# A change to a kernel

A Trainium2 kernel in Tile. Each change is traced through the code before it is run; then its result is given, and at the end why.

## The inputs

From the reference program:

~~~python
D_MODEL = 1024
BATCH = 1
SEQ = 1024
DEPTH = 2
DEC_BATCH = 1
DEC_SEQ = 32
PAST_LEN = 256
CHUNK = 64
N_A = DEPTH // 2
N_B = DEPTH - N_A
POOL_WINDOWS = (2, 4, 8, 16)
POOL_GROUP = D_MODEL // 8
POOL_WIDTH = 4 * POOL_GROUP
POOL_HIST = max(POOL_WINDOWS) - 1
N_DIFF_HEADS = 4
DIFF_HEAD_DIM = D_MODEL // 16
DIFF_V_DIM = 2 * DIFF_HEAD_DIM
DIFF_Q_WIDTH = N_DIFF_HEADS * 2 * DIFF_HEAD_DIM
DIFF_OUT_WIDTH = N_DIFF_HEADS * DIFF_V_DIM
N_MEM = 256
N_MEM_HEADS = 4
MEM_HEAD_DIM = D_MODEL // 8
MEM_WIDTH = N_MEM_HEADS * MEM_HEAD_DIM
MIX_IN = POOL_WIDTH + MEM_WIDTH
MIX_OUT = POOL_WIDTH + MEM_WIDTH
D_FF = 4 * D_MODEL
Q_BLOCK = 128
EPS = 1e-6
kernel_name = "yoco_pool_diffattn_streaming_step"
_drawn_inputs = setup_inputs
def setup_inputs(seed: int = 0) -> dict:
    key = jax.random.key(seed)
    ks = iter(jax.random.split(key, 32))
    f32 = jnp.float32
    nrm = lambda shape, s=1.0: jax.random.normal(next(ks), shape, f32) * s
    gain = lambda shape: 1.0 + 0.05 * jax.random.normal(next(ks), shape, f32)
    return {
        "x_prompt": nrm((BATCH, SEQ, D_MODEL)),
        "x_sample": nrm((DEC_BATCH, DEC_SEQ, D_MODEL)),
        "mem_prompt": nrm((BATCH, N_MEM, D_MODEL)),
        "cache_k": nrm((DEC_BATCH, PAST_LEN, N_DIFF_HEADS, DIFF_V_DIM)),
        "cache_v": nrm((DEC_BATCH, PAST_LEN, N_DIFF_HEADS, DIFF_V_DIM)),
        "cache_mem_k": nrm((DEPTH, DEC_BATCH, N_MEM, N_MEM_HEADS, MEM_HEAD_DIM)),
        "cache_mem_v": nrm((DEPTH, DEC_BATCH, N_MEM, N_MEM_HEADS, MEM_HEAD_DIM)),
        "state_pool": nrm((N_A, DEC_BATCH, POOL_HIST, POOL_WIDTH)),
        "g_attn": gain((DEPTH, D_MODEL)),
        "w_in": nrm((DEPTH, D_MODEL, MIX_IN), D_MODEL ** -0.5),
        "w_out": nrm((DEPTH, MIX_OUT, D_MODEL), MIX_OUT ** -0.5),
        "g_mem": gain((DEPTH, D_MODEL)),
        "w_mem_kv": nrm((DEPTH, D_MODEL, 2 * MEM_WIDTH), D_MODEL ** -0.5),
        "g_ffn": gain((DEPTH, D_MODEL)),
        "w_ff1": nrm((DEPTH, D_MODEL, D_FF), D_MODEL ** -0.5),
        "w_ff2": nrm((DEPTH, D_FF, D_MODEL), D_FF ** -0.5),
        "w_pool": nrm((N_A, 4, POOL_GROUP, POOL_GROUP), POOL_GROUP ** -0.5),
        "pool_scale": gain((N_A, POOL_WIDTH)),
        "lambda_qk": nrm((N_B, 4, DIFF_HEAD_DIM), 0.1),
        "g_subln": gain((N_B, DIFF_V_DIM)),
        "g_kv": gain((D_MODEL,)),
        "w_kv": nrm((D_MODEL, 2 * N_DIFF_HEADS * DIFF_V_DIM), D_MODEL ** -0.5),
        "g_final": gain((D_MODEL,)),
    }
def setup_inputs(seed=0):
    import zlib
    import numpy as np
    out = dict(_drawn_inputs(seed))
    spreads = {}
    factors = {'g_subln': 4.257}
    for name, (base, spread) in spreads.items():
        noise = np.random.default_rng([zlib.crc32(name.encode()), seed]).standard_normal(out[name].shape)
        drawn = base * np.exp(spread * noise) if base else spread * noise
        out[name] = __import__('jax').numpy.asarray(drawn.astype(out[name].dtype))
    for name, factor in factors.items():
        out[name] = (out[name] * factor).astype(out[name].dtype)
    return out
~~~

## The kernel

This version passes the check below. Parts that the changes do not touch are left out, as marked.

~~~python
import math
from contextlib import ExitStack
import numpy as np
import concourse.bass as bass
import concourse.tile as tile
from concourse import mybir
F32 = mybir.dt.float32
F32R = mybir.dt.float32r
AF = mybir.ActivationFunctionType
ALU = mybir.AluOpType
AX = mybir.AxisListType
D = 1024
SEQ = 1024
NS = 32
NT = SEQ + NS
GW = 352
# ... lines 17 to 19 left out
EPS = 1e-6
LAM_INIT = 0.8 - 0.6 * math.exp(-0.3)
SLOPES = [2.0 ** (-2 * (h + 1)) for h in range(4)]
SC_MEM = 128.0 ** -0.5
SC_DIFF = 64.0 ** -0.5
NB = 16
NW = 8
NRAW = 6
NWB = 14
# ... lines 29 to 34 stand in the diff
class Kern:
    def __init__(self, ctx, tc, t):
        self.ctx, self.tc, self.nc, self.t = ctx, tc, tc.nc, t
    def mm3(self, ps, ah, al, bh, bl, first, last, more=False):
        mm = self.nc.tensor.matmul
        mm(ps, lhsT=ah, rhs=bh, start=first, stop=False, skip_group_check=more)
        mm(ps, lhsT=ah, rhs=bl, start=False, stop=False, skip_group_check=more)
        self.last_mm = mm(ps, lhsT=al, rhs=bh, start=False, stop=last, skip_group_check=more)
    def split(self, hi, lo, src, lo_eng=None):
        self.nc.scalar.copy(hi, src)
        (lo_eng or self.nc.vector).tensor_tensor(lo, src, hi.bitcast(F32), ALU.subtract)
# ... lines 46 to 70 left out
    def raw_tile(self, src):
        raw = self.wpool.tile([128, 4, 128], F32, tag="wraw", name="wraw", bufs=NRAW)
        self.nc.sync.dma_start(raw.rearrange("p a b -> p (a b)"), src)
        return raw
    def weight_load(self):
        if self.wstop:
            return
        w = next(self.wlist, None)
        if w is None:
            self.wstop = True
# ... lines 81 to 89 stand in the diff
    def weight_split(self):
        nc = self.nc
        if not self.wraw:
            self.weight_load()
        if not self.wraw:
            return
        raws, gcol, eng = self.wraw.pop(0)
        if gcol is not None:
            for a, raw in enumerate(raws):
                g = self.gains[:, gcol + 4 * a:gcol + 4 * a + 4].unsqueeze(2).broadcast_to([128, 4, 128])
                nc.gpsimd.tensor_tensor(raw, raw, g, ALU.mult)
        self.wready.append([self.part(raw, eng) for raw in raws])
    def weight(self):
        while len(self.wready) < 1 + self.ahead:
            n = len(self.wready)
            self.weight_split()
            if len(self.wready) == n:
                break
        return self.wready.pop(0)
    def dense(self, ps, W, g, turn=False):
        steps = self.g_dense(ps, W, g)
        with self.tc.issue_after(self.last_mm.ins) if turn else ExitStack():
            next(steps)
        for _ in steps:
            pass
    def g_dense(self, ps, W, g, chunks=range(C)):
        for c in chunks:
            hi, lo = W[c // 4]
            self.mm3(ps, hi[:, c % 4, :], lo[:, c % 4, :], self.xh[g][:, c, :], self.xl[g][:, c, :],
# ... lines 119 to 122 left out
    def stile(self):
        return self.xtile() if self.xbanks else self.sctile()[:, :512]
    def xtile(self):
        return self.psum.tile([128, 512], F32, tag="xb", name="xb", bufs=4)
    def banks(self, xbanks):
# ... lines 128 to 131 left out
        self.psum_pool = self.tc.tile_pool(name=f"ps{self.n_pools}", bufs=1, space=bass.MemoryType.PSUM, reuse_waits="tile")
        self.psum = self.psum_pool.__enter__()
    def mmtile(self):
        return self.psum.tile([128, 512], F32, tag="mm", name="mm", bufs=2)
# ... lines 136 to 139 left out
    def alloc_x(self, g):
        h = self.xpool.tile([128, C, GW], F32R, tag=f"xh{g}", name=f"xh{g}")
        l = self.xpool.tile([128, C, GW], F32R, tag=f"xl{g}", name=f"xl{g}")
        self.xh[g], self.xl[g] = h, l
    def after(self, tiles, fn):
        self.pend.append([tiles, fn])
    def tick(self):
        due = [x for x in self.pend if x[0] <= 1]
        self.pend = [[n - 1, fn] for n, fn in self.pend if n > 1]
        for _, fn in due:
            fn()
    def sumsq_add(self, acc, x, first, pool, N=GW, tag="sq", eng=None):
        nc = self.nc
        if first:
# ... lines 154 to 157 left out
        (eng or nc.vector).tensor_tensor(acc, acc, sq, ALU.add)
    def rstd(self, acc, n, r, pool=None, tile=None, out=False):
# ... lines 160 to 162 left out
        acc = acc if isinstance(acc, list) else [acc]
        for i, part in enumerate(acc):
            nc.tensor.matmul(ps, lhsT=self.ones, rhs=part, start=i == 0, stop=i == len(acc) - 1)
        y = (pool or self.base).tile([128, N], F32, tag="rs_y", name="rs_y", bufs=1)
# ... lines 167 to 169 left out
        nc.vector.scalar_tensor_tensor(r, ps, n * EPS, r, ALU.add, ALU.mult)
        nc.vector.tensor_scalar(r, r, -0.5 / n, 1.5, ALU.mult, ALU.add)
        nc.vector.tensor_tensor(ps if out else r, r, y, ALU.mult)
        return ps
    def new_rs(self, g):
        self.rs[g] = self.xpool.tile([128, GW], F32, tag=f"rs{g}", name=f"rs{g}")
        return self.rs[g]
    def take(self, x, g, c, gcol=None, pool=(1, 3, 5)):
        h, lo = self.xh[g][:, c, :], self.xl[g][:, c, :]
        if gcol is None:
            self.split(h, lo, x, self.nc.gpsimd if c in pool else self.nc.vector)
            return
        gain = self.gains[:, gcol + c:gcol + c + 1]
        self.nc.scalar.mul(h, x, gain)
        self.nc.vector.scalar_tensor_tensor(lo, x, gain, h.bitcast(F32), ALU.mult, ALU.subtract)
    def setup(self):
        nc, t, ctx, tc = self.nc, self.t, self.ctx, self.tc
        self.done = set()
        self.pu, self.pend, self.last_exp, self.last_add = {}, [], None, None
        self.wlist, self.wraw, self.wready, self.ahead, self.wstop = self.weights(), [], [], 1, False
# ... lines 190 to 196 stand in the diff
        self.gains = b.tile([128, 69], F32, name="gains")
        self.ones = b.tile([128, 128], F32, name="ones")
        nc.vector.memset(self.ones, 1.0)
        self.epsc = b.tile([128, 1], F32, name="epsc")
        nc.vector.memset(self.epsc, EPS)
        self.kscr = [[self.dram.tile([128, 256], F32, name=f"kscr{l}{h}") for h in range(4)] for l in range(2)]
        self.vscr = [[self.dram.tile([128, 2, 128], F32, name=f"vscr{l}{h}") for h in range(4)] for l in range(2)]
        self.oscr = [[self.dram.tile([128, NT], F32, name=f"oscr{l}{c}") for c in range(8)] for l in range(2)]
        self.xscr = [self.dram.tile([128, C, GW], F32, name=f"xscr{g}") for g in range(NG)]
    def setup_late(self, b):
# ... lines 207 to 210 left out
        self.claim(b, (("os", 512, 2),))
# ... lines 212 to 224 left out
        nc.vector.tensor_reduce(sm, pr, AX.X, ALU.add)
# ... lines 226 to 228 left out
        nc.vector.tensor_scalar(self.lam, ex[:, 0:1], ex[:, 1:2], LAM_INIT, ALU.subtract, ALU.add)
# ... lines 230 to 234 left out
    def mem_rstd(self, p):
        self.mr = p.tile([128, 256], F32, tag="mr", name="mr")
        acc = p.tile([128, 256], F32, tag="mks", name="macc", bufs=2)
        for c in range(C):
            self.sumsq_add(acc, self.mx[:, c, :], c == 0, p, 256, "mvs", self.nc.gpsimd)
        self.rstd(acc, D, self.mr)
    def mem_gain(self, l, p):
        for _ in self.mem_gains(l, p):
            pass
# ... lines 244 to 257 left out
    def mem_kv(self, l, j, p):
        nc, t = self.nc, self.t
        W = self.weight()
        ps = self.dntile()[:, :256]
        for c in range(C):
            hi, lo = W[c // 4]
            self.mm3(ps, hi[:, c % 4, :], lo[:, c % 4, :], self.mh[:, c, :], self.ml[:, c, :], c == 0, c == C - 1)
# ... lines 265 to 273 left out
    def mem_v(self, l, j, s, p):
# ... lines 275 to 278 left out
        s2 = p.tile([128, 2, 128], F32, tag="mvs", name="mvs", bufs=2)
        nc.scalar.copy(s2.rearrange("p a b -> p (a b)"), pt)
        nc.sync.dma_start(t["mem_v"][l, j - 4], s2)
        nc.sync.dma_start(self.vscr[l][j - 4], s2)
    def mem_project(self, l, h, p, out, qs, gate=()):
        nc = self.nc
        W = self.weight()
# ... lines 286 to 288 left out
        for g in range(NG):
            ps = self.dntile()[:, :GW]
            yield from self.g_dense(ps, W, g)
            qf = p.tile([128, GW], F32, tag="qf", name="qf", bufs=2)
            nc.vector.tensor_tensor(qf, ps, self.rs[g], ALU.mult)
            for a, lo, hi in ((0, 0, 512), (1, 512, SEQ)):
                lo, hi = max(lo, g * GW), min(hi, (g + 1) * GW)
                if lo < hi:
                    s = slice(lo - 512 * a, hi - 512 * a)
                    self.split(q[a][:, 0, s], q[a][:, 1, s], qf[:, lo - g * GW:hi - g * GW], nc.gpsimd)
# ... lines 299 to 301 left out
    def mem_load_kv(self, l, h, p):
# ... lines 303 to 307 left out
        self.split(k[:, 0], k[:, 1], kr)
        vr = p.tile([128, 2, 128], F32, tag="mkr", name="mvr", bufs=1)
        nc.sync.dma_start(vr, self.vscr[l][h])
        self.split(v[:, 0], v[:, 1], vr)
        return k, v
    def mem_scores(self, p, kv, q, key):
# ... lines 314 to 326 left out
        self.done.add(key)
        yield 0.33
    def mem_values(self, l, h, half, p, kv, pr):
# ... lines 330 to 332 left out
        for a in range(2):
# ... lines 334 to 337 left out
            ph = p.tile([128, 512], F32R, tag="aTh", name="aTh", bufs=2)
            pl = p.tile([128, 512], F32R, tag="aTl", name="aTl", bufs=2)
            self.split(ph, pl, pt)
            parts.append((ph, pl))
            yield 0.6
        po = self.mmtile()
        for a in range(2):
            self.mm3(po, v[:, 0, a], v[:, 1, a], parts[a][0], parts[a][1], a == 0, a == 1)
            yield 0.65
        if h < 3:
            o = p.tile([128, 512], F32, tag="os", name="mo", bufs=2)
            nc.scalar.copy(o, po)
            nc.sync.dma_start(self.oscr[l][4 + h][:, 512 * half:512 * half + 512], o)
            self.done.add(("o", l, h, half))
            return
        for g in range(NG):
            a, b = max(512 * half, g * GW), min(512 * half + 512, (g + 1) * GW)
            if a < b:
                s = slice(a - g * GW, b - g * GW)
                self.split(self.xh[g][:, C - 1, s], self.xl[g][:, C - 1, s], po[:, a - 512 * half:b - 512 * half])
    def mem_sample(self, l, p, qs):
# ... lines 359 to 365 left out
        self.done.add(("m", l, "s"))
# ... lines 367 to 375 left out
        nc.scalar.copy(aT, pt)
        yield from self.wait(2)
        po = self.mmtile()[:, :128]
        for h in range(4):
            for a in range(2):
                b = 128 * a + NS * h
                nc.tensor.matmul(po[:, NS * h:NS * h + NS], lhsT=vc[:, h, a, :], rhs=aT[:, b:b + NS],
                                 start=a == 0, stop=a == 1)
        o = p.tile([128, 4, NS], F32, tag="os", name="oss", bufs=2)
        nc.scalar.copy(o.rearrange("p a b -> p (a b)"), po)
# ... lines 386 to 388 left out
        self.split(self.xh[2][:, C - 1, s], self.xl[2][:, C - 1, s], o[:, 3, :])
        self.done.add(("o", l, "s"))
        yield 0.6
    def mem_unit(self, l, p, fill, qq, sample):
        for h in range(4):
# ... lines 394 to 397 left out
            if h == 3:
                self.need(fill, self.done, ("x", l))
# ... lines 400 to 404 left out
    def until(self, key):
        while key not in self.done:
            yield None
    def wait(self, w):
        while w > 0:
            yield 1.0
            w -= 1.0
    def drive(self, units, fill, ratio):
        self.queue, self.side, self.round = [], [], 0
        for unit in units:
            while self.step(unit, fill, ratio):
                pass
        idle = iter(())
        while self.queue or self.side:
            self.step(idle, fill, ratio)
    def step(self, unit, fill, ratio):
        w = next(unit, None)
        alive = w is not None
        owed = w or 0.0
        while self.queue and self.queue[0][0] <= self.round:
            t = next(self.queue[0][1], None)
            if t is None:
                self.queue.pop(0)
# ... lines 428 to 430 left out
        for x in list(self.side):
            t = next(x, None)
# ... lines 433 to 438 left out
        while owed > 0:
            t = next(fill, -1.0)
# ... lines 441 to 444 left out
    def weave(self, main, other):
        for i, w in enumerate(main):
# ... lines 447 to 449 left out
        for _ in other:
# ... lines 451 to 457 left out
        while k not in where:
            t = next(fill, 0.0)
            assert t is not None or k in where
    def softmax(self, p, sc, P, n, W, scale, tag="pA3"):
# ... lines 462 to 489 left out
    def pool_project(self, g, p):
        W = self.weight()
# ... lines 492 to 495 left out
    def pool_diff(self, g, p, U, out):
# ... lines 497 to 503 left out
        for k in range(g + 1):
            lo, sh = (2 << k) - 1, 1 << k
# ... lines 506 to 521 left out
        for lo, hi in ((0, 512), (512, SEQ)):
# ... lines 523 to 537 left out
    def mix0(self, U, mp):
        nc, t = self.nc, self.t
        with self.tc.tile_pool(name="att0", bufs=1, reuse_waits="tile") as p:
# ... lines 541 to 553 left out
    def claim(self, p, tags):
        for tag, n, bufs in tags:
            p.tile([128, n], F32, tag=tag, name=tag, bufs=bufs)
# ... lines 557 to 586 left out
    def diff_project(self, h, p, out, smp):
        nc, t = self.nc, self.t
        W = self.weight()
# ... lines 590 to 595 left out
        W = self.weight()
# ... lines 597 to 604 left out
        W = self.weight()
        Q = []
        for g in range(NG):
# ... lines 608 to 611 left out
            lo, end = g * GW, min((g + 1) * GW, SEQ)
            if h:
                yield from self.until(("s", h - 1, (end - 1) // 256))
            while lo < end:
                n = lo // 256
                hi = min(end, 256 * (n + 1))
# ... lines 618 to 621 left out
                for c in range(2):
                    b = slice(64 * c, 64 * c + 64)
                    self.split(q[b, c, 0, s], q[b, c, 1, s], qf[b, lo - g * GW:hi - g * GW], nc.gpsimd)
                lo = hi
                if hi == 256 * (n + 1):
# ... lines 627 to 633 left out
    def diff_keys(self, h, d, p, smp):
# ... lines 635 to 638 left out
        for a in range(4):
            s = slice(256 * a, 256 * a + 256)
            nc.scalar.copy(KS[0:64, 0, s], kst[0:64, s])
            nc.scalar.copy(KS[64:128, 1, s], kst[64:128, s])
# ... lines 643 to 646 left out
    def diff_vals(self, h, d, p, smp):
# ... lines 648 to 651 left out
        for b in range(2):
# ... lines 653 to 656 left out
            self.split(V[:, 0, 4 * b:4 * b + 4, :].rearrange("p a b -> p (a b)"),
# ... lines 658 to 661 left out
        nc.scalar.copy(smp["v"][:, h, :], pt[:NS, :128])
        self.done.add(("v", h))
        yield 0.3
    def combine(self, p, P, W, p0, p1, r0, lr1):
        nc = self.nc
        nc.scalar.mul(p1[:P, :W], p1[:P, :W], lr1)
        nc.vector.scalar_tensor_tensor(p0[:P, :W], p0[:P, :W], r0, p1[:P, :W], ALU.mult, ALU.subtract)
    def diff_scores(self, h, pair, p, d, A):
# ... lines 670 to 673 left out
        for i in (2 * pair, 2 * pair + 1):
# ... lines 675 to 678 left out
            for c in range(2):
# ... lines 680 to 691 left out
                if c:
                    pr = p.tile([128, Wk], F32, tag="p1", name="pr", bufs=1)
# ... lines 694 to 705 left out
            A.append(prs[0])
            if i % 2:
                self.done.add(("s", h, pair))
            yield 0.33 * (pair + 1)
    def diff_values(self, h, pair, p, d, A):
# ... lines 711 to 713 left out
        po = None
        for kk in range(0, nk + 2, 2):
            if kk:
                if po is None:
                    po = self.mmtile()[:, :256]
                for a in range(2):
                    k = kk - 2 + a
                    self.mm3(po, V[:, 0, k, :], V[:, 1, k, :], ah[:, 256 * a:256 * a + 256],
                             al[:, 256 * a:256 * a + 256], k == 0, k == nk - 1)
            if kk < nk:
                pt = self.mmtile()
                for a in range(2):
                    for i in range(2):
                        k = 128 * (kk + a)
                        nc.tensor.transpose(pt[:, 256 * a + 128 * i:256 * a + 128 * i + 128], A[i][:, k:k + 128],
# ... lines 729 to 731 left out
                self.split(ah, al, pt)
                yield 0.9
        of = p.tile([128, 256], F32, tag="of", name="of", bufs=2)
        nc.scalar.copy(of, po)
# ... lines 736 to 748 left out
    def diff_sample(self, p, smp):
# ... lines 750 to 764 left out
        nc.vector.tensor_tensor(sb.rearrange("p (a b) -> p a b", a=2),
                                sc.rearrange("p (a b) -> p a b", a=2)[:, :, :288],
                                self.dists.unsqueeze(1).broadcast_to([128, 2, 288]), ALU.add)
# ... lines 768 to 776 left out
        nc.scalar.copy(aT[:, :256], pt[:, :256])
        nc.scalar.copy(aT[:NS, 256:], pt[:NS, 256:384])
        yield from self.wait(2)
        po = self.mmtile()[:, :128]
        for h in range(4):
            o = po[:, NS * h:NS * h + NS]
# ... lines 783 to 787 left out
        of = p.tile([128, 128], F32, tag="of", name="ofs", bufs=2)
        nc.scalar.copy(of, po)
# ... lines 790 to 794 left out
    def diff_unit(self, p, fill, dd, smp):
        for h in range(4):
# ... lines 797 to 802 left out
            for pair in range(4):
                A = []
                yield from self.backlog(2)
                yield from self.diff_scores(h, pair, p, d, A)
                self.later(3, self.diff_values(h, pair, p, d, A))
        self.side.append(self.diff_sample(p, smp))
    def mix1(self):
        self.nq, self.nmk = 4, 1
        with self.tc.tile_pool(name="attd", bufs=1, reuse_waits="tile") as self.pd, \
                self.tc.tile_pool(name="att1", bufs=1, reuse_waits="tile") as p:
            dd, qq = {}, {}
            self.qp = p
            self.claim(self.pd, (("kst", NT, 1), ("vst", NT, 1), ("ks", 2 * SEQ, 1), ("v", 2 * SEQ, 1), ("pA2", 768, 2),
                                 ("std", 8, 4), ("pad", 672, 1)))
            self.claim(p, (("q", 1024, self.nq), ("qf", GW, 2), ("st", 16, 4), ("pA3", 1024, 2), ("aTh", 512, 2),
                           ("aTl", 512, 2), ("mkr", 256, 1), ("mk", 512, 1), ("pad", 128, 1)))
            self.setup_late(p)
            self.claim(p, (("mv", 512, 1), ("p1", 1024, 1), ("rs_y", 256, 1), ("rs_r", 256, 1), ("sq", 256, 1),
# ... lines 821 to 836 left out
    def new_x(self, l):
        for g in range(NG):
            self.alloc_x(g)
        self.done.add(("x", l))
    def open_tiles(self, l):
        W = self.W = {}
        self.open = []
        for c in range(C - 1):
# ... lines 845 to 848 left out
            if c < 3:
                W[c] = self.weight()
        places = [(0, 0), (0, 1), (0, 2), (1, 0), (1, 1), (1, 2)]
        for n, (g, j) in enumerate(places):
# ... lines 853 to 857 left out
            yield from self.g_dense(ps, W[j], g, range(C - 1))
    def head(self, l, c):
        for g in range(NG):
            o = self.wpool.tile([128, 512], F32, tag="wraw", name="o", bufs=NRAW)[:, :GW]
            self.nc.sync.dma_start(o, self.oscr[l][c][:, g * GW:(g + 1) * GW])
            self.take(o, g, c, pool=())
    def tail(self, l):
        nc, t = self.nc, self.t
        xin = t["xT"] if l == 0 else self.xscr
        with self.tc.tile_pool(name=f"s{l}", bufs=1, reuse_waits="tile") as sp, \
                self.tc.tile_pool(name=f"ff{l}", bufs=1, reuse_waits="tile") as p:
            self.claim(sp, tuple((f"s{g}", C * GW, 1) for g in range(NG)))
            x = [p.tile([128, C, GW], F32, name=f"x{g}") for g in range(NG)]
            acc = [self.sum_tile(p, g) for g in range(NG)]
            self.claim(p, (("sq", GW, 2),))
            for g in range(NG):
# ... lines 874 to 885 stand in the diff
    def bank(self):
        self.turn += 1
        return (self.mmtile, self.mmtile, self.dntile, self.dntile)[self.turn % 4]()[:, :GW]
    def project(self, l, sp, p, po, x, acc):
        nc = self.nc
        self.turn = -1
# ... lines 892 to 898 stand in the diff
                pass
            added(g, j, ps)
# ... lines 901 to 908 stand in the diff
                self.dense(ps, W[j], g, True)
                added(g, j, ps)
# ... lines 911 to 929 stand in the diff
        return out
    def operand(self, name, pool, tag):
        self.X[name] = pool.tile([128, 2, 4, GW], F32R, tag=tag, name=name)
    def put(self, name, s, src, pool=False):
        self.split(self.X[name][:, 0, s, :], self.X[name][:, 1, s, :], src[:, s, :], self.nc.gpsimd if pool else None)
    def normed(self, l, g, x, half, po):
        out = po.tile([128, 4, GW], F32, tag="xf", name="xf", bufs=4)
        for c in range(0, 4, 2):
            for i in (c, c + 1):
                self.norm(l, g, x, 4 * half + i, out[:, i, :])
            yield out, slice(c, c + 2)
    def operands0(self, l, sp, po, x, acc):
        self.rs[0] = self.rstd(acc, D, self.new_rs(0), out=True)
        self.X, self.x0 = {}, []
        for half, name in enumerate(("B11", "B21")):
            self.operand(name, sp, f"s{half}")
            for out, s in self.normed(l, 0, x, half, po):
# ... lines 947 to 985 stand in the diff
            at = STEPS * (b + 1) + LAG
            self.plan_weights("r", b, at, (-14, -12, -5, -4), (2, 4, 11, 10), (
                ("A11", -7), ("A12", -4), ("S2", 9), ("S3", 13), ("S1", 14), ("S4", 17), ("A21", 24), ("A22", 26)))
# ... lines 989 to 1002 stand in the diff
                self.pos()
                if self.at > STEPS + LAG:
                    next(second, None)
        for _ in second:
            pass
# ... lines 1008 to 1014 stand in the diff
    def job(self, at, fn):
        self.jobs.append((at, fn))
    def pos(self):
        self.at += 1
        while self.jobs and self.jobs[0][0] <= self.at:
            self.jobs.pop(0)[1]()
    def block(self, kind, b, k):
        u, i = (k % 2, k // 2) if kind == "a" else (k // 2, k % 2)
        src = self.t["w_ff1" if kind == "a" else "w_ff2"][32 * self.l + 2 * b + i]
        self.raws[kind, b, k] = self.raw_tile(src[:, 512 * u:512 * u + 512])
    def plan_weights(self, kind, b, at, loads, sums, parts):
        nc = self.nc
        S = {}
        def raw(k):
            return self.raws[kind, b, k]
        def add(k):
            S[k] = S[2] if k == 4 else self.ph.tile([128, 4, 128], F32, tag="ws", name="ws", bufs=3)
            x, y, op = ((2, 3, ALU.add), (1, 0, ALU.subtract), (0, 2, ALU.subtract), (1, 2, ALU.subtract))[k - 1]
            x = S[1] if k == 2 else raw(x)
            y = S[2] if k == 4 else raw(y)
            nc.vector.tensor_tensor(S[k], x, y, op)
# ... lines 1036 to 1047 stand in the diff
            self.job(at + o, lambda k=k: add(k + 1))
        for k, o in parts:
            self.job(at + o, lambda k=k: part(k))
    def low(self, kind, k):
        return self.nc.vector
    def role(self, k, b=0):
# ... lines 1054 to 1060 stand in the diff
        h = h or self.role(k, b)
        self.nc.scalar.activation(h, src, AF.Relu)
        self.nc.scalar.activation(h, h, AF.Square)
        self.H[b][k] = h
    def steps(self, ps, b, a, x, first=True, last=True, more=False):
        hi, lo = self.A["a", b, a]
        for c in range(4):
            if isinstance(x, int):
                bh, bl = self.xh[2][:, 4 * x + c, :], self.xl[2][:, 4 * x + c, :]
            else:
                bh, bl = self.X[x][:, 0, c, :], self.X[x][:, 1, c, :]
            self.mm3(ps, hi[:, c, :], lo[:, c, :], bh, bl, first and c == 0, last and c == 3, more)
            yield
    def onto(self, ps, b, a, x):
        yield from self.steps(ps, b, a, x, first=False, more=True)
    def plain(self, ps, b, i):
        for n in (0, 1) if i == 1 else (1, 0):
            yield from self.steps(ps, b, f"A{i}{n + 1}", n, n == i - 1, n != i - 1)
        self.hidden(b, f"G{i}", ps)
    def copy(self, k, ps):
        out = self.role(k)
        self.nc.scalar.copy(out, ps)
        return out
    def sum_of(self, b, k, x, ps):
        h = self.role(k)
        self.nc.vector.tensor_tensor(h, x, ps, ALU.add)
        self.hidden(b, k, h, h)
    def ff1(self, b):
        u, z = self.D[b % 2], self.D[1 - b % 2]
        self.H[b] = {}
        yield from self.steps(u, b, "A11", "B11")
        p1 = self.copy("p1", u)
        yield from self.plain(z, b, 1)
        yield from self.onto(u, b, "S2", "T2")
        u2 = self.copy("u2", u)
        yield from self.steps(z, b, "A12", "B21")
        self.sum_of(b, "B11", p1, z)
        yield from self.onto(u, b, "S3", "T3")
        u3 = self.copy("u3", u)
        yield from self.steps(z, b, "S1", "T1")
        self.sum_of(b, "B22", u3, z)
        yield from self.onto(u, b, "A22", "T4")
        self.hidden(b, "B21", u)
        yield from self.onto(z, b, "S4", "B22")
# ... lines 1105 to 1137 stand in the diff
        self.H[b][k, "p"] = hi, lo
    def plan_hidden(self, b, at):
        def sub(out, a, c):
            h = self.H[b]
            h[out] = self.role(out)
            self.nc.gpsimd.tensor_tensor(h[out], h[a], h[c], ALU.subtract)
        for k, o in (("B11", -7), ("G1", -3), ("G2", -2), ("B22", 4), ("B21", 5), ("T2", 9), ("T1", 13), ("T3", 14),
                     ("T4", 33)):
            self.job(at + o, lambda k=k: self.hidden_part(b, k))
        for o, out, a, c in ((-27, "T1", "B12", "B11"), (-25, "T2", "B22", "T1"), (-23, "T3", "B22", "B12"),
                             (2, "T4", "B21", "T2")):
            self.job(at + o, lambda out=out, a=a, c=c: sub(out, a, c))
    def ff2_pair(self, b, x):
        nc = self.nc
        H = self.H[b]
        X = [self.xtile()[:, :GW] for _ in range(4)]
        def add(g, j, u, ps):
            xj = x[g][:, j + 4 * u, :]
            nc.vector.tensor_tensor(xj, xj, ps, ALU.add)
        def product(ps, a, k, j, first=True, last=True, more=False):
            hi, lo = self.A["r", b, a]
            self.mm3(ps, hi[:, j, :], lo[:, j, :], *H[k, "p"], first, last, more)
        def chain(a, k, j, g, u, first=False):
            product(X[j], a, k, j, first, True, not first)
            yield
            add(g, j, u, X[j])
        def plain(u, a1, a2, j):
            ps = self.mmtile()[:, :GW]
            product(ps, a1, "G1", j, True, False)
            yield
            product(ps, a2, "G2", j, False, True)
            yield
            add(2, j, u, ps)
        for j in range(4):
            yield from chain("A11", "B11", j, 0, 0, True)
        for j in range(4):
            yield from plain(0, "A11", "A12", j)
        for j in range(4):
            ps = self.mmtile()[:, :GW]
            product(ps, "A12", "B21", j)
            yield
            add(0, j, 0, ps)
        for j in range(4):
            yield from chain("S2", "T2", j, 1, 0)
        Y = {}
        for n, j in ((1, 0), (0, 0), (1, 1), (0, 1), (2, 0), (0, 2), (2, 1), (1, 2), (0, 3), (1, 3), (2, 2), (2, 3)):
            if n == 0:
                yield from chain("S3", "T3", j, 1, 1)
                continue
            if n == 1:
                Y[j] = self.mmtile()[:, :GW]
                product(Y[j], "S1", "T1", j)
            else:
                product(Y[j], "S4", "B22", j, False, True, True)
            yield
            add(1, j, 2 - n, Y[j])
        for j in range(4):
            yield from plain(1, "A21", "A22", j)
        for j in range(4):
            yield from chain("A22", "T4", j, 0, 1)
    def plan_last(self, sp):
        place = []
        def late(k):
            n = len(place) % 4
            t = sp.tile([128, 4, 2, GW], F32R, tag=f"s{len(place) // 4}", name="h2") if n == 0 else place[-1]
            place.append(t)
            self.hidden_part(NB - 1, k, t[:, n])
        at = STEPS * (NB - 1)
        for k, o in (("B11", 12), ("B22", 14), ("B21", 16), ("B12", 18), ("G1", 19), ("G2", 20)):
            self.job(at + o, lambda k=k: self.hidden_part(NWB, k))
        for k, o in (("G1", 15), ("B11", 22), ("B22", 30), ("B21", 34), ("B12", 39), ("G2", 46)):
            self.job(at + o, lambda k=k: late(k))
        n = 0
        for u in range(2):
            for b in range(NWB, NB):
                for i in range(2):
                    self.job(at + 18 + 2 * n, lambda b=b, k=2 * u + i: self.block("r", b, k))
                    self.job(at + 28 + 2 * n, lambda b=b, k=2 * u + i: self.row(b, k))
                    n += 1
    def row(self, b, k):
        self.A["r", b, k] = self.part(self.raws["r", b, k], self.low("r", k))
    def ff2_last(self, l, p, x):
        nc = self.nc
        acc = [self.sum_tile(p, g) for g in range(NG)]
        rows = [(b, i) for b in range(NWB, NB) for i in range(2)]
        for g in ORDER:
            if l == 0:
                self.alloc_x(g)
            for j in range(8):
                ps = (self.dntile if j % 2 else self.mmtile)()[:, :GW]
                for n, (b, i) in enumerate(rows):
                    k = f"G{i + 1}" if g == 2 else f"B{i + 1}{g + 1}"
                    hi, lo = self.A["r", b, 2 * (j // 4) + i]
                    self.mm3(ps, hi[:, j % 4, :], lo[:, j % 4, :], *self.H[b][k, "p"], n == 0, n == len(rows) - 1)
                self.tick()
                xj = x[g][:, j, :]
                nc.vector.tensor_tensor(xj, xj, ps, ALU.add)
                if l and g == ORDER[-1] and j == 7:
                    sq = p.tile([128, GW], F32, tag="sq", name="sq", bufs=2)
                    nc.scalar.activation(sq, xj, AF.Square)
                    acc[g] = [acc[g], sq]
                else:
                    self.sumsq_add(acc[g], xj, j == 0, p)
                if l == 0:
                    self.take(xj, g, j, pool=())
                else:
                    k = GFIN + j
                    nc.scalar.mul(xj, xj, self.gains[:, k:k + 1])
            if l == 0:
                nc.sync.dma_start(self.xscr[g], x[g])
            if l == 0 or g != ORDER[-1]:
                self.after(2 if g == ORDER[-1] else 4, lambda g=g: self.finish(l, g, p, x[g], acc[g]))
            else:
                self.finish(l, g, p, x[g], acc[g])
            if g == ORDER[0]:
                self.weight_split()
                self.weight_load()
    def finish(self, l, g, p, x, acc):
        nc = self.nc
        r = self.new_rs(g)
        self.rstd(acc, D, r)
# ... lines 1259 to 1263 left out
    def x_dma(self, g, xg, first=0):
        nc, t = self.nc, self.t
        for a in range(first, 4):
            nc.sync.dma_start(xg[:, 2 * a:2 * a + 2], t["xT"][g, :, 2 * a:2 * a + 2])
    def x_sums(self, g, xg, p):
        acc = p.tile([128, GW], F32, tag="acc", name=f"acc{g}", bufs=3)
        for c in range(C):
            self.sumsq_add(acc, xg[:, c, :], c == 0, p)
        return acc
    def warm(self, p, n):
# ... lines 1274 to 1276 left out
        for _ in range(n):
            self.nc.tensor.matmul(ps, lhsT=w[:, :128], rhs=w, start=True, stop=True)
    def start(self, U):
        nc, t, tc = self.nc, self.t, self.tc
        with tc.tile_pool(name="pre", bufs=1, reuse_waits="tile") as pre:
            x = [pre.tile([128, C, GW], F32, name=f"x{g}") for g in reversed(range(NG))][::-1]
            W = [[], []]
            raws = []
            src = next(self.wlist)[0]
            for a in range(2):
                raw = self.wpool.tile([128, 4, 128], F32, tag="wraw", name="wraw", bufs=NRAW)
                nc.scalar.dma_start(raw.rearrange("p a b -> p (a b)"), src[:, 512 * a:512 * a + 512])
                raws.append(raw)
# ... lines 1290 to 1299 left out
            self.ident = self.base.tile([128, 128], F32, name="ident")
# ... lines 1301 to 1303 left out
            for a in range(2):
                W[0].append(self.part(raws[a], nc.vector))
# ... lines 1306 to 1308 left out
            W[1] = self.wready.pop(0)
            banks = [[self.dntile(), self.mmtile()] for _ in range(2)]
            sc = self.sctile()
            banks.append([sc[:, :512], sc[:, 512:]])
            acc = []
            for g in range(NG):
# ... lines 1315 to 1318 left out
                for k in range(2):
                    for _ in self.g_dense(banks[g][k][:, :GW], W[k], g):
                        pass
                    if g == NG - 1:
                        self.factors(acc, k, banks, U)
                acc.append(self.x_sums(g, x[g], pre))
            self.factors(acc, 2, banks, U)
    def factors(self, acc, g, banks, U):
        with self.tc.issue_after(self.last_mm.ins):
            self.rstd(acc[g], D, self.new_rs(g))
        for k in range(2):
            self.pool_take(banks[g][k], U[k], g)
    def run(self):
# ... lines 1332 to 1334 left out
        self.banks(False)
        with self.tc.tile_pool(name="mem", bufs=1, reuse_waits="tile") as mp:
            self.claim(mp, (("wph", 512, 1), ("wpl", 512, 1), ("memx", 2048, 1), ("mh", 2048, 1), ("ml", 2048, 1),
                            ("mr", 256, 1), ("mks", 256, 2), ("mvs", 256, 2)))
            with self.tc.tile_pool(name="mq0", bufs=1, reuse_waits="tile") as self.qp:
# ... lines 1340 to 1343 left out
        self.banks(False)
# ... lines 1345 to 1366 left out
def kernel(**inputs):
# ... lines 1368 to 1380 left out
    arr["w_ff2"] = a["w_ff2"].reshape(64, 128, D)
# ... lines 1382 to 1411 left out
~~~

## The check

Each version is built for the chip and then run in the instruction-level simulator with its race detector on. The run must end, and the outputs must be finite and agree with the reference within bounds. A version can fail by a data race, a semaphore race, a deadlock, NaN or inf, wrong values, a read of memory that it has not written, or a refusal by the build. The simulator fills memory that was never written with NaN and refuses most reads of bytes that still belong to an earlier tile. Tile gives a tile its slot at its first write; tiles of one tag take their slots in the order in which the code first writes them, while other ready work may be reordered; a deadlock over slots is found when the kernel is built. The race detector takes semaphore waits and drains, with what follows from them, as order. Queue order serves between TensorE's matmuls and transposes, except in the row-tile case below; on another engine it does not order a compute instruction's write after an earlier compute instruction's read, whatever the distance. It also counts as data races, when nothing orders them, two engines on one PSUM bank and 32-partition quadrant, reads included; two matmuls from different row tiles of one tiling mode into one bank and quadrant; and two Pool instructions in which different Q7 cores both read or both write the same 16 partitions, the cores being counted from each operand's start partition. A wait on an engine's compute instruction covers its earlier compute instructions. Most reads of SBUF or PSUM bytes last written under another tensor's name are refused, padding included.

## Change 1, to the kernel above

~~~diff
--- before.py
+++ after.py
@@ -29,6 +29,7 @@
 WARM = 9
 STEPS = 44
 LAG = 22
+T2_AT, T_AT = 4, 16
 ORDER = (2, 0, 1)
 YOFF = 896
 GA, GM, GF, GKV, GFIN, PSC, GSUB = 0, 16, 32, 48, 56, 64, 68
@@ -81,9 +82,11 @@
         else:
             self.wraw.append(([self.raw_tile(w[0][:, 512 * a:512 * a + 512]) for a in range(2)],) + w[1:])
     def part(self, src, eng):
-        pool, n = self.wdest
-        hi = pool.tile([128, 4, 128], F32R, tag="whi", name="whi", bufs=n)
-        lo = pool.tile([128, 4, 128], F32R, tag="wlo", name="wlo", bufs=n)
+        if self.wplace:
+            hi, lo = self.wplace.pop(0), self.wplace.pop(0)
+        else:
+            hi = self.wpool.tile([128, 4, 128], F32R, tag="whi", name="whi", bufs=NW)
+            lo = self.wpool.tile([128, 4, 128], F32R, tag="wlo", name="wlo", bufs=NW)
         self.nc.scalar.copy(hi, src)
         eng.tensor_tensor(lo, src, hi.bitcast(F32), ALU.subtract)
         return hi, lo
@@ -190,7 +193,7 @@
         self.base = ctx.enter_context(tc.tile_pool(name="base", bufs=1))
         self.dram = ctx.enter_context(tc.tile_pool(name="dram", bufs=1, space=bass.MemoryType.DRAM))
         self.wpool = ctx.enter_context(tc.tile_pool(name="wpool", bufs=1))
-        self.wdest = self.wpool, NW
+        self.wplace = None
         self.xpool = ctx.enter_context(tc.tile_pool(name="xpool", bufs=1))
         self.xh, self.xl, self.rs = [None] * NG, [None] * NG, [None] * NG
         b = self.base
@@ -874,12 +877,16 @@
                 nc.sync.dma_start(x[g][:, 0:3], xin[g][:, 0:3])
             for g in range(NG):
                 nc.sync.dma_start(x[g][:, 3:8], xin[g][:, 3:8])
-            with self.tc.tile_pool(name=f"out{l}", bufs=1, reuse_waits="tile") as po:
-                self.claim(po, (("whi", 512, 2), ("wlo", 512, 2), ("xf", 4 * GW, 4)))
-                self.project(l, sp, p, po, x, acc)
-            with self.tc.tile_pool(name=f"h2{l}", bufs=1, reuse_waits="tile") as ph:
-                self.claim(ph, (("ws", 512, 3),) + tuple((k, GW, 1) for k in ("b11", "b12", "b21", "b22", "g1")))
-                self.ff(l, sp, p, ph, x, acc)
+            with self.tc.tile_pool(name=f"h1{l}", bufs=1, reuse_waits="tile") as ph:
+                self.claim(ph, (("ws", 512, 3),) + tuple((k, GW, 1) for k in ("b12", "b21", "b22")))
+                self.l, self.p, self.ph = l, p, ph
+                self.raws, self.A, self.H = {}, {}, {}
+                with self.tc.tile_pool(name=f"out{l}", bufs=1, reuse_waits="tile") as po:
+                    self.claim(po, (("xf", 4 * GW, 4),))
+                    self.project(l, sp, p, po, x, acc)
+                    self.ff_first(l, sp, po, x, acc)
+                with self.tc.tile_pool(name=f"h2{l}", bufs=1, reuse_waits="tile") as self.ph2:
+                    self.ff(l, sp, x)
     def sum_tile(self, p, g):
         pool = p if g < 2 else self.xpool
         return pool.tile([128, GW], F32, tag=f"acc{g}", name=f"acc{g}")
@@ -892,7 +899,7 @@
         def added(g, j, ps):
             nc.vector.tensor_tensor(x[g][:, j, :], x[g][:, j, :], ps, ALU.add)
             self.sumsq_add(acc[g], x[g][:, j, :], j == first[g], p, eng=nc.gpsimd if g < 1 else None)
-        first = (0, 0, 3)
+        first = (0, 0, 7)
         W = self.W
         for g, j, ps in self.open:
             for _ in self.g_dense(ps, W[j], g, range(C - 1, C)):
@@ -901,8 +908,11 @@
         self.banks(True)
         self.ahead = 0
         for j in range(3, 8):
-            self.wdest = (po, 2) if j == 7 else (self.wpool, NW)
+            if j == 7:
+                w = sp.tile([128, 4, 4, 128], F32R, tag="s2", name="w7")
+                self.wplace = [w[:, i] for i in range(4)]
             W[j] = self.weight()
+        self.wplace = None
         for g in range(2):
             for j in range(3, 8):
                 ps = self.bank()
@@ -911,19 +921,23 @@
             if g == 0:
                 self.after(1, lambda: self.operands0(l, sp, po, x[0], acc[0]))
         more = self.operands1(l, sp, p, po, x[1], acc[1])
-        for n, j in enumerate((3, 4, 5, 6, 7, 0, 1, 2)):
+        for n, j in enumerate((7, 3, 4, 5, 6, 0, 1, 2)):
             ps = self.bank()
             self.dense(ps, W[j], 2, True)
             added(2, j, ps)
-            if n < 3:
-                self.wdest = self.wpool, NW
-                W[n] = self.weight()
-            if n:
-                next(more, None)
-        for _ in more:
-            pass
+            if 0 < n < 4:
+                W[n - 1] = self.weight()
+            next(more, None)
+            if n == 3:
+                for k in range(4):
+                    self.block("a", 0, k)
+            if n > 3:
+                self.row0(n - 4)
+        self.more = more
         self.ahead = 1
         self.weight_load()
+    def row0(self, k):
+        self.A["a", 0, ("A11", "A12", "A21", "A22")[k]] = self.part(self.raws["a", 0, k], self.nc.vector)
     def norm(self, l, g, x, c, out):
         k = GF + 8 * l + c
         self.nc.vector.scalar_tensor_tensor(out, x[:, c, :], self.gains[:, k:k + 1], self.rs[g], ALU.mult, ALU.mult)
@@ -947,39 +961,40 @@
                 self.put(name, s, out)
             self.x0.append(out)
     def operands1(self, l, sp, p, po, x, acc):
-        def sub(out, a, b):
+        def sub(name, tag, out, a, b):
+            self.operand(name, self.xpool, tag)
             for s in (slice(0, 2), slice(2, 4)):
                 self.nc.vector.tensor_tensor(out[:, s], a[:, s], b[:, s], ALU.subtract)
-                yield s
+                self.put(name, s, out)
+                yield
         b11, b21 = self.x0
         self.rs[1] = self.rstd(acc, D, self.new_rs(1), out=True)
+        yield
         self.operand("B22", sp, "s2")
-        for name, tag in (("T1", "xh0"), ("T2", "xl0"), ("T3", "xh1"), ("T4", "xl1")):
-            self.operand(name, self.xpool, tag)
         for b22, s in self.normed(l, 1, x, 1, po):
             self.put("B22", s, b22)
         yield
+        self.operand("B12", self.xpool, "xl1")
         for b12, s in self.normed(l, 1, x, 0, po):
-            pass
-        for name, out, a, b in (("T1", b11, b12, b11), ("T3", b12, b22, b12), ("T2", b22, b22, b11),
-                                ("T4", b21, b21, b22)):
-            yield
-            for s in sub(out, a, b):
-                self.put(name, s, out)
-    def operands2(self, l, ph, x, acc):
+            self.put("B12", s, b12)
+        yield
+        yield from sub("T1", "xh0", b11, b12, b11)
+        self.done.add(("T1", l))
+        yield
+        yield from sub("T2", "xl0", b22, b22, b11)
+        yield from sub("T3", "xh1", b12, b22, b12)
+        yield from sub("T4", "xl1", b21, b21, b22)
+    def operands2(self, l, x, acc):
         self.rs[2] = self.rstd(acc, D, self.new_rs(2), out=True)
         yield
         self.alloc_x(2)
         for c in range(C):
-            xg = self.norm(l, 2, x, c, ph.tile([128, GW], F32, tag="h2h", name="xf", bufs=5))
-            self.split(self.xh[2][:, c, :], self.xl[2][:, c, :], xg, self.nc.gpsimd if c % 2 else None)
+            xg = self.norm(l, 2, x, c, self.xtile()[:, :GW])
+            self.split(self.xh[2][:, c, :], self.xl[2][:, c, :], xg)
             yield
-    def ff(self, l, sp, p, ph, x, acc):
-        self.l, self.p, self.ph = l, p, ph
-        self.at, self.jobs = 0, []
-        self.wdest = self.wpool, NW
-        self.raws, self.A, self.H = {}, {}, {}
-        for b in range(NB):
+    def ff_first(self, l, sp, po, x, acc):
+        self.at, self.jobs = -4, []
+        for b in range(1, NB):
             self.plan_weights("a", b, STEPS * b, (-14, -12, -9, -8), (-3, -1, 9, 10), (
                 ("A11", -7), ("A12", 0), ("S2", 5), ("S3", 12), ("S1", 16), ("A22", 20), ("A21", 23), ("S4", 24)))
         for b in range(NWB):
@@ -989,14 +1004,17 @@
             self.plan_hidden(b, at)
         self.plan_last(sp)
         self.jobs.sort(key=lambda x: x[0])
-        while self.jobs[0][0] < 0:
-            self.jobs.pop(0)[1]()
         self.D = [self.dntile()[:, :GW] for _ in range(2)]
-        third = self.operands2(l, ph, x[2], acc[2])
+        third = self.operands2(l, x[2], acc[2])
         for _ in self.ff1_first():
             self.pos()
-            if self.at > 4:
+            if self.at > T2_AT:
                 next(third, None)
+            if self.at > T_AT:
+                next(self.more, None)
+        for _ in self.more:
+            pass
+    def ff(self, l, sp, x):
         second = self.second(x)
         for b in range(1, NB):
             for _ in self.ff1(b):
@@ -1008,7 +1026,7 @@
         while self.jobs:
             self.jobs.pop(0)[1]()
         self.wstop = False
-        self.ff2_last(l, p, x)
+        self.ff2_last(l, self.p, x)
     def second(self, x):
         for b in range(NWB):
             yield from self.ff2_pair(b, x)
@@ -1036,12 +1054,6 @@
         def part(k):
             src = S[int(k[1])] if k[0] == "S" else raw(("A11", "A12", "A21", "A22").index(k))
             self.A[kind, b, k] = self.part(src, self.low(kind, k))
-        if kind == "a" and b == 0:
-            for k in range(4):
-                self.job(-20, lambda k=k: self.block(kind, b, k))
-            for k in ("A11", "A12", 1, 2, "S1", "S2", 3, 4, "S4", "S3", "A22", "A21"):
-                self.job(-10, lambda k=k: add(k) if isinstance(k, int) else part(k))
-            return
         for k, o in enumerate(loads):
             self.job(at + o, lambda k=k: self.block(kind, b, k))
         for k, o in enumerate(sums):
@@ -1054,7 +1066,8 @@
         pool, tag, bufs = {"p1": (self.xpool, "rs0", 1), "u2": (self.xpool, "rs1", 1), "G2": (self.xpool, "rs2", 1),
                            "T4": (self.xpool, "acc2", 1), "u3": (self.p, "acc0", 1), "T1": (self.p, "acc1", 1),
                            "T2": (self.p, "sq", 2), "T3": (self.p, "sq", 2),
-                           "G1": (self.ph, "g1", 1) if b % 2 else (self.base, "rs_y", 1)}.get(
+                           "B11": (self.ph2, "b11", 1) if b else (self.p, "acc0", 1),
+                           "G1": (self.ph2, "g1", 1) if b % 2 else (self.base, "rs_y", 1)}.get(
             k, (self.ph, k.lower(), 1))
         return pool.tile([128, GW], F32, tag=tag, name=k.lower(), bufs=bufs)
     def hidden(self, b, k, src, h=None):
@@ -1105,33 +1118,20 @@
         self.sum_of(b, "B12", u2, z)
         yield from self.plain(u, b, 2)
     def ff1_first(self):
-        u, z = self.D
         m = [self.mmtile()[:, :GW] for _ in range(2)]
         self.H[0] = {}
-        yield from self.steps(u, 0, "A11", "B11")
-        p1 = self.copy("p1", u)
-        yield from self.steps(m[0], 0, "A12", "B21")
-        self.sum_of(0, "B11", p1, m[0])
-        yield from self.steps(z, 0, "S1", "T1")
-        yield from self.onto(u, 0, "S2", "T2")
-        u2 = self.copy("u2", u)
-        yield from self.steps(m[1], 0, "S4", "B22")
-        b12 = self.role("B12")
-        self.nc.vector.tensor_tensor(b12, u2, m[1], ALU.add)
-        yield from self.onto(u, 0, "S3", "T3")
-        u3 = self.copy("u3", u)
-        self.nc.vector.tensor_tensor(b12, b12, z, ALU.add)
-        self.hidden(0, "B12", b12, b12)
-        self.sum_of(0, "B22", u3, z)
-        yield from self.onto(u, 0, "A22", "T4")
-        self.hidden(0, "B21", u)
-        yield from self.plain(z, 0, 1)
-        yield from self.plain(u, 0, 2)
+        for g, banks in enumerate((self.D, m)):
+            for i in range(2):
+                for n in range(2):
+                    yield from self.steps(banks[i], 0, f"A{i + 1}{n + 1}", f"B{n + 1}{g + 1}", n == 0, n == 1)
+                self.hidden(0, f"B{i + 1}{g + 1}", banks[i])
+        for i in range(2):
+            yield from self.plain(self.D[i], 0, i + 1)
     def hidden_part(self, b, k, place=None):
         if place is None:
             t = ("h2", 5) if k[0] != "G" else (k.lower(), 1)
-            hi = self.ph.tile([128, GW], F32R, tag=t[0] + "h", name="h2h", bufs=t[1])
-            lo = self.ph.tile([128, GW], F32R, tag=t[0] + "l", name="h2l", bufs=t[1])
+            hi = self.ph2.tile([128, GW], F32R, tag=t[0] + "h", name="h2h", bufs=t[1])
+            lo = self.ph2.tile([128, GW], F32R, tag=t[0] + "l", name="h2l", bufs=t[1])
         else:
             hi, lo = place[:, 0], place[:, 1]
         self.split(hi, lo, self.H[b][k], self.nc.gpsimd)
~~~

### Trace

1. The hunks in the diff's order.
 - Constants `T2_AT, T_AT = 4, 16`.
 - `part`: slots come from `wplace` if it is non-empty, else from `wpool` whi/wlo with NW = 8.
 - `setup`: `wplace = None`.
 - `tail`: new pool h1 (ws ×3, b12, b21, b22) around out (xf ×4); h2 opens afterwards as `ph2`.
 - `project`: first = 7 for g = 2; W[7] goes into sp's tag s2; the g = 2 order starts at 7; `more` is stepped from n = 0; block-0 raws load at n = 3; `row0` runs at n = 4..7.
 - `operands1`: B12 becomes an operand in xl1; T tiles are allocated one by one, in the order T1, T2, T3, T4.
 - `operands2`: normed x goes into PSUM xb tiles.
 - `ff` is split into `ff_first` and `ff`; `at` starts at -4; jobs of block 0 of kind "a" are gone.
 - `role`: B11 moves to ph2, or to acc0 for b = 0. `ff1_first` becomes plain products. `hidden_part` uses ph2.

2. Do the `wplace` pops match? `weight_split` calls `part` once per raw, two raws, two pops each: four. `w` is [128, 4, 4, 128], so each `w[:, i]` is [128, 4, 128]. With `ahead` at 0, `weight` splits only when `wready` is empty, so at j = 7 the split is W[7]'s. The list is then empty and is reset to None. The tile has 2048 floats against the claimed 2816, so it fits.

3. Does B22, also on tag s2, collide with w7? The g = 2 order puts j = 7 at n = 0, its last reader. The first `next(more)` after that only does `rstd` and yields; B22 is first written at n = 1. Its slot waits for the n = 0 matmuls, which need nothing of B22. No cycle arises there.

4. whi slots: W[3..6] hold eight. After j = 3 at n = 1, W[0] takes W[3]'s two; at n = 2, W[1] takes W[4]'s; at n = 3, W[2] takes W[5]'s. `row0(0)` and `row0(1)` take W[6]'s, whose last reader is n = 4. `row0(2)` at n = 6 and `row0(3)` at n = 7 take W[0]'s, whose last reader is n = 5. Every request follows the last reader of the slot it takes. The names A11, A12, A21, A22 match what `ff1_first` reads.

5. Accumulator start: for g = 2, `j == first[g]` with 7 is the first j visited, so acc[2] is written before it is added to. The opened places name only g = 0 and 1.

6. `operands1`, resumed by hand. n = 0: rstd. n = 1: B22 operand. n = 2: B12 operand. n = 3 and 4: T1 halves. n = 5: the extra yield. n = 6 and 7: T2 halves. Left for `ff_first`: T3 and T4, two halves each.

7. Are the in-place values right? x0 holds b11 and b21; b22 and b12 are the third and fourth xf tiles. The lines are:
`sub("T1", "xh0", b11, b12, b11)`: b11 becomes B12 − B11 = T1.
`sub("T2", "xl0", b22, b22, b11)`: b22 becomes B22 − T1 = T2. The original B22 values in this tile are gone.
`sub("T3", "xh1", b12, b22, b12)`: b12 becomes b22 − b12, with b22 now T2, so T2 − B12 = B22 − 2·B12 + B11.
The removed tuple ran T1, T3, T2, T4, so that T3 was B22 − B12. The difference is T1 itself, of the same size as the operands.
Could the scheduler restore the old order? No: Tile tracks the read of b22 after its write, so T3 reads T2 on every schedule. The B22 operand in s2 is a separate split copy and is not what `sub` reads.

8. Is T4 hurt too? `sub("T4", "xl1", b21, b21, b22)` gives B21 − T2, which is what the earlier order gave as well. Only T3 is altered.

9. Who reads T3? `ff1_first` no longer uses any T. But `ff1(b)` for b = 1..15 has `yield from self.onto(u, b, "S3", "T3")`, followed by `u3 = self.copy("u3", u)` and `sum_of(b, "B22", u3, z)`; u then goes on to B21. So hidden values B22 and B21 of fifteen of sixteen blocks carry an extra S3·T1 term through Relu and Square. They reach x through the second product and `ff2_last`. The values are finite and well away from the reference.

10. B12 and T4 share xl1 with one buffer. The loop counter is -4 + n after yield n, so `more` resumes at n = 21: T3 at 21 and 22, T4 at 23 and 24. B12 is read at yields 17–20 and again at 25–28. T4's first write therefore waits for matmuls traced after it. Do those matmuls need T4's copies? They need A21, B12 and bank m[1], all produced earlier. Other ready work may pass a blocked write, so no cycle is seen.

11. `operands2`: the DVE reads x from SBUF and one PSUM tensor (rs[2], the bank from `rstd(out=True)`) and writes fp32 PSUM in another bank. One PSUM tensor input is the limit, by the Trainium skill's PSUM page, and it is kept. The split then reads PSUM on ScalarE and VectorE only; GpSimd was taken out of that call. `stile` gives rs[2] one xb bank, leaving three for the eight xg tiles, each released after its split.

12. ph2 before it opens: first-block roles b12, b21, b22 are in ph, B11 in acc0, G1 in rs_y and G2 in rs2. `ff1_first` makes 48 yields, ending at at = 44; the line giving `plan_hidden`'s `at` is left out. Taken as STEPS + LAG = 66, as in the `plan_weights` line, its first `hidden_part` is at 59, inside `ff`. u3 of b = 1 also uses acc0, at about 68, after that read. Space: out holds 4 × 5632 = 22528 bytes; ph2 holds ten h2 tiles, four g1/g2 parts, b11 and g1, 16 × 1408 = 22528, in the space that out gives back.

13. Weighing: slots, banks and operand legality close on the printed lines. The xl1 wait is the only possible deadlock, and it has no cycle. The overwritten b22 is certain on every schedule and gives finite numbers. The forecast is a run that ends and disagrees with the reference, because T3 is computed after T2 has overwritten b22.

Verdict before the run: it gives wrong values (chance of passing: 4 in 100).

### Result

The version deadlocked.

~~~text
DeadlockException: Deadlock detected!
Tile u3_4018 (needed by I-4019, InstTensorCopy from kernel.py::1095) is waiting for a slot of tag 'acc0' of pool 'ff0' (bufs=1); all of that tag's slots are held by b11_3979.
Tile wraw_4558 (needed by I-4559, InstDMACopy from kernel.py::74) is waiting for a slot of tag 'wraw' (without tag= or offset=, a tile's tag is its name) of pool 'wpool' (bufs=6); all of that tag's slots are held by wraw_4125, wraw_4143, wraw_4314, wraw_4334, wraw_4410, wraw_4420.
Tile whi_4398 (needed by I-4400, InstTensorCopy from kernel.py::90) is waiting for a slot of tag 'whi' (without tag= or offset=, a tile's tag is its name) of pool 'wpool' (bufs=8); all of that tag's slots are held by whi_3971, whi_3992, whi_4006, whi_4165, whi_4235, whi_4288, whi_4355, whi_4382.
Tile mm_4575 (needed by I-4576, InstMatmult from kernel.py::41) is waiting for a slot of tag 'mm' (without tag= or offset=, a tile's tag is its name) of pool 'ps2' (bufs=2); all of that tag's slots are held by mm_4533, mm_4551.
Tile ws_4515 (needed by I-4516, InstTensorTensor from kernel.py::1053) is waiting for a slot of tag 'ws' (without tag= or offset=, a tile's tag is its name) of pool 'h10' (bufs=3); all of that tag's slots are held by ws_4205, ws_4223, ws_4495.
If the tiles on a line above must be live at the same time, raise bufs= for their tag or give some of them another tag.
  line 1398, in kernel: with tile.TileContext(nc) as tc, ExitStack() as ctx:
~~~

## Trying a fix

The first line is the root: `u3_4018` waits for tag `acc0`, held by `b11_3979`. `sum_of` calls `self.role(k)`, so `b` stays 0 and block 1's B11 also gets the new `acc0` place. In `ff1(1)` it is written after 20 yields; `u3` asks for the single slot four yields later. B11 is released only after its part and T1 = B12 − B11 are made. B12 needs z, which `sum_of` for B22 must read first, and that needs `u3`: a cycle. The other lines are likely work held up behind it. A repair can give the block number to `role` there, keeping the first block's place; the other printed bare calls ask for names whose place ignores `b`. Step 7's fault remains: T3 must be taken before T2 overwrites `b22`.

~~~diff
--- before.py
+++ after.py
@@ -982,6 +982,6 @@
         self.done.add(("T1", l))
         yield
+        yield from sub("T3", "xh1", b12, b22, b12)
         yield from sub("T2", "xl0", b22, b22, b11)
-        yield from sub("T3", "xh1", b12, b22, b12)
         yield from sub("T4", "xl1", b21, b21, b22)
     def operands2(self, l, x, acc):
@@ -1096,5 +1096,5 @@
         return out
     def sum_of(self, b, k, x, ps):
-        h = self.role(k)
+        h = self.role(k, b)
         self.nc.vector.tensor_tensor(h, x, ps, ALU.add)
         self.hidden(b, k, h, h)
~~~

Block 1's B11 goes to `b11` in `ph2`, already open, and `acc0` is free for `u3` once block 0's B11 has been split, likely at 59 against about 68. `ph2` then comes to 16 tiles of 1408 bytes, 22528, as `out` had. T3 becomes B22 − B12, and T2 and T4 keep their values; `xh1` has no reader left when T3 is written. The left-out lines and a later fault hidden by the deadlock are the remaining risk, so passing is likely. Chance of passing: 82 in 100.

The patched version passed the check.

The patched version passed in the simulator (it was not run on a chip). That bears out the `acc0` cycle and leaves no deadlock behind it. The `sum_of` line cures the fault, adds no wait and gives up no part of the change. Another tag for `u3` would also break the cycle, at the cost of space. The T3 swap follows from step 7, but no run tested it alone.

## Why change 1 failed

A slot stays held until its tile's last reader, so a one-buffer tag deadlocks when that reader depends on the next tile of the tag. This comes from Tile's slot rule. Before the change B11 had its own tag `b11` in every block, so the bare `self.role(k)` did no harm: only G1's place depended on b, and G1 does not go through `sum_of`. The build stops here, so no program exists.

The trace in hindsight. Step 12 went wrong: "u3 of b = 1 also uses acc0, at about 68, after that read". It compared u3 only with block 0's B11, taking from step 1 that later blocks use `ph2`. No step checked which callers pass b. `hidden` does, in `h = h or self.role(k, b)`, but `sum_of` hands it a ready h. Step 12's sum of 16 tiles in `ph2` errs for the same reason: on the printed lines no call of the failing version puts a B11 there, so it has 15, and the patch makes it 16.

Step 13's "slots, banks and operand legality close" and its claim that the xl1 wait is the only possible deadlock are false for the same reason. Step 11's bank for rs[2] rests on lines of `rstd` that are left out. Step 12 also says that the line giving `plan_hidden`'s `at` is left out. It is printed, `at = STEPS * (b + 1) + LAG`, and gives the same 66 for block 0.

Steps 7 to 9 hold on the code: T3 is computed from the overwritten b22. No run shows it, since the build of the failing version stops first and the patched version computes T3 before T2.

To carry over. When a change makes a tile's place depend on an argument that has a default, check every caller that omits the argument, and for a one-buffer tag check that each holder's last reader does not depend on the next tile of that tag.
